# Closing layer norm of the feed-forward output: the last column piece of the upper rows shared among the tensor, scalar and vector engines

A Trainium2 kernel in raw Bass, reviewed for correctness before it was run.

## The reference

~~~python
import jax, jax.numpy as jnp
from jax import lax
import numpy as np
D_MODEL = 1024
BATCH = 1
SEQ = 256
DEPTH = 1
MEM_LEN = 256
MOBA_HEADS = D_MODEL // 128
MOBA_HEAD_DIM = 64
MOBA_WIDTH = MOBA_HEADS * MOBA_HEAD_DIM
MOBA_BLOCK = 256
MOBA_TOPK = 3
MOBA_Q_CHUNK = 32
GLA_HEADS = 4
GLA_VAL_DIM = (D_MODEL // 2) // GLA_HEADS
GLA_KEY_DIM = GLA_VAL_DIM // 2
GLA_K_WIDTH = GLA_HEADS * GLA_KEY_DIM
GLA_V_WIDTH = GLA_HEADS * GLA_VAL_DIM
GLA_GATE_RANK = 16
GLA_GATE_TEMP = 16.0
GLA_CHUNK = 64
MIX_WIDTH = MOBA_WIDTH + GLA_V_WIDTH
IN_SPLITS = (MOBA_WIDTH, MOBA_WIDTH, MOBA_WIDTH, GLA_K_WIDTH, GLA_K_WIDTH, GLA_V_WIDTH, GLA_V_WIDTH, GLA_GATE_RANK)
IN_WIDTH = 3 * MOBA_WIDTH + 2 * GLA_K_WIDTH + 2 * GLA_V_WIDTH + GLA_GATE_RANK
XATTN_HEADS = 4
XATTN_HEAD_DIM = D_MODEL // XATTN_HEADS
D_FF = 4 * D_MODEL
LN_EPS = 1e-5
RMS_EPS = 1e-6
DEEPNORM_ALPHA = (2.0 * DEPTH) ** 0.25
DEEPNORM_BETA = (8.0 * DEPTH) ** -0.25
kernel_name = "hymba_moba_gla_deepnorm_layer"
def _heads(t, n_heads):
    b, s, _ = t.shape
    return t.reshape(b, s, n_heads, -1).transpose(0, 2, 1, 3)
def _merge(t):
    b, h, s, d = t.shape
    return t.transpose(0, 2, 1, 3).reshape(b, s, h * d)
def _layer_norm(x, g, b):
    xf = x.astype(jnp.float32)
    mu = jnp.mean(xf, axis=-1, keepdims=True)
    var = jnp.mean(jnp.square(xf - mu), axis=-1, keepdims=True)
    return ((xf - mu) * lax.rsqrt(var + LN_EPS) * g + b).astype(x.dtype)
def _alibi_slopes(n_heads):
    return 2.0 ** (-8.0 * jnp.arange(1, n_heads + 1, dtype=jnp.float32) / n_heads)
def _moba(q, k, v):
    B, H, S, dh = q.shape
    s_pad = -(-S // MOBA_BLOCK) * MOBA_BLOCK
    pad = [(0, 0), (0, 0), (0, s_pad - S), (0, 0)]
    q, k, v = jnp.pad(q, pad), jnp.pad(k, pad), jnp.pad(v, pad)
    nb = s_pad // MOBA_BLOCK
    topk = min(MOBA_TOPK, nb)
    scale = dh ** -0.5
    slopes = _alibi_slopes(H)
    kb = k.reshape(B, H, nb, MOBA_BLOCK, dh)
    vb = v.reshape(B, H, nb, MOBA_BLOCK, dh)
    kmean = jnp.mean(kb.astype(jnp.float32), axis=3)
    gate = jnp.einsum('bhsd,bhnd->bhsn', q.astype(jnp.float32), kmean)
    qblk = jnp.arange(s_pad) // MOBA_BLOCK
    past = jnp.arange(nb)[None, :] < qblk[:, None]
    gate = jnp.where(past, gate, -jnp.inf)
    gval, gidx = lax.top_k(gate, topk)
    gvalid = jnp.isfinite(gval)
    bi = jnp.arange(B)[:, None, None, None]
    hi = jnp.arange(H)[None, :, None, None]
    blk_off = jnp.arange(MOBA_BLOCK)
    def chunk(c):
        t0 = c * MOBA_Q_CHUNK
        qc = lax.dynamic_slice_in_dim(q, t0, MOBA_Q_CHUNK, axis=2)
        idx = lax.dynamic_slice_in_dim(gidx, t0, MOBA_Q_CHUNK, axis=2)
        valid = lax.dynamic_slice_in_dim(gvalid, t0, MOBA_Q_CHUNK, axis=2)
        tpos = t0 + jnp.arange(MOBA_Q_CHUNK)
        blk = t0 // MOBA_BLOCK
        k_own = lax.dynamic_index_in_dim(kb, blk, axis=2, keepdims=False)
        v_own = lax.dynamic_index_in_dim(vb, blk, axis=2, keepdims=False)
        dist_own = tpos[:, None] - (blk * MOBA_BLOCK + blk_off)[None, :]
        s_own = jnp.einsum('bhqd,bhkd->bhqk', qc, k_own).astype(jnp.float32) * scale
        s_own = s_own - slopes[:, None, None] * dist_own.astype(jnp.float32)
        s_own = jnp.where(dist_own >= 0, s_own, -jnp.inf)
        k_sel = kb[bi, hi, idx]
        v_sel = vb[bi, hi, idx]
        dist_sel = tpos[:, None, None] - (idx[..., None] * MOBA_BLOCK + blk_off)
        s_sel = jnp.einsum('bhqd,bhqjkd->bhqjk', qc, k_sel).astype(jnp.float32) * scale
        s_sel = s_sel - slopes[None, :, None, None, None] * dist_sel.astype(jnp.float32)
        s_sel = jnp.where(valid[..., None], s_sel, -jnp.inf)
        s_all = jnp.concatenate([s_own, s_sel.reshape(B, H, MOBA_Q_CHUNK, topk * MOBA_BLOCK)], axis=-1)
        p = jax.nn.softmax(s_all, axis=-1).astype(v.dtype)
        p_own = p[..., :MOBA_BLOCK]
        p_sel = p[..., MOBA_BLOCK:].reshape(B, H, MOBA_Q_CHUNK, topk, MOBA_BLOCK)
        o = jnp.einsum('bhqk,bhkd->bhqd', p_own, v_own) + jnp.einsum('bhqjk,bhqjkd->bhqd', p_sel, v_sel)
        return o
    out = lax.map(chunk, jnp.arange(s_pad // MOBA_Q_CHUNK))
    out = out.transpose(1, 2, 0, 3, 4).reshape(B, H, s_pad, dh)
    return out[:, :, :S].astype(q.dtype)
def _gla(q, k, v, log_a):
    B, H, S, dk = q.shape
    dv = v.shape[-1]
    C = GLA_CHUNK
    n = S // C
    def to_chunks(t):
        return t.astype(jnp.float32).reshape(B, H, n, C, t.shape[-1]).transpose(2, 0, 1, 3, 4)
    xs = (to_chunks(q * (dk ** -0.5)), to_chunks(k), to_chunks(v), to_chunks(log_a))
    causal = jnp.tril(jnp.ones((C, C), dtype=bool))
    def step(state, inp):
        qc, kc, vc, gc = inp
        b = jnp.cumsum(gc, axis=2)
        o_inter = jnp.einsum('bhtd,bhde->bhte', qc * jnp.exp(b), state)
        diff = b[:, :, :, None, :] - b[:, :, None, :, :]
        decay = jnp.exp(jnp.where(causal[:, :, None], diff, -jnp.inf))
        attn = jnp.einsum('bhtd,bhsd,bhtsd->bhts', qc, kc, decay)
        o_intra = jnp.einsum('bhts,bhse->bhte', attn, vc)
        b_last = b[:, :, -1:, :]
        new_state = jnp.exp(b_last[:, :, 0, :])[..., None] * state + jnp.einsum('bhsd,bhse->bhde', kc * jnp.exp(b_last - b), vc)
        return new_state, o_inter + o_intra
    init = jnp.zeros((B, H, dk, dv), jnp.float32)
    _, out = lax.scan(step, init, xs)
    return out.transpose(1, 2, 0, 3, 4).reshape(B, H, S, dv)
def _hybrid_mixer(h, w_in, w_gate_up, b_gate, gla_norm_g, w_mix_o):
    proj = h @ w_in
    cuts = np.cumsum(IN_SPLITS)[:-1].tolist()
    qa, ka, va, qg, kg, vg, rg, glr = jnp.split(proj, cuts, axis=-1)
    moba_o = _merge(_moba(_heads(qa, MOBA_HEADS), _heads(ka, MOBA_HEADS), _heads(va, MOBA_HEADS)))
    log_a = jax.nn.log_sigmoid((glr @ w_gate_up + b_gate).astype(jnp.float32)) / GLA_GATE_TEMP
    o = _gla(_heads(qg, GLA_HEADS), _heads(kg, GLA_HEADS), _heads(vg, GLA_HEADS), _heads(log_a, GLA_HEADS))
    o = o * lax.rsqrt(jnp.mean(jnp.square(o), axis=-1, keepdims=True) + RMS_EPS) * gla_norm_g
    gla_o = (_merge(o) * jax.nn.silu(rg.astype(jnp.float32))).astype(h.dtype)
    mix = jnp.concatenate([moba_o, gla_o], axis=-1)
    return mix @ w_mix_o
def _mem_xattn(h, mem, w_xq, w_xkv, w_xo):
    q = _heads(h @ w_xq, XATTN_HEADS)
    k, v = jnp.split(mem @ w_xkv, 2, axis=-1)
    k, v = _heads(k, XATTN_HEADS), _heads(v, XATTN_HEADS)
    s = jnp.einsum('bhsd,bhmd->bhsm', q, k).astype(jnp.float32) * (XATTN_HEAD_DIM ** -0.5)
    p = jax.nn.softmax(s, axis=-1).astype(v.dtype)
    return _merge(jnp.einsum('bhsm,bhmd->bhsd', p, v)) @ w_xo
def _sq_relu_mlp(h, w_ff1, w_ff2):
    return jnp.square(jax.nn.relu(h @ w_ff1)) @ w_ff2
def setup_inputs(seed: int = 0) -> dict:
    key = jax.random.key(seed)
    ks = jax.random.split(key, 32)
    f32 = jnp.float32
    def nrm(k, shape, fan_in, gain=1.0):
        return jax.random.normal(k, shape, f32) * (gain * fan_in ** -0.5)
    L = DEPTH
    b = DEEPNORM_BETA
    in_gains = (1.0, 1.0, b, 1.0, 1.0, b, 1.0, 1.0)
    pieces = [nrm(ks[10 + i], (L, D_MODEL, w), D_MODEL, g) for i, (w, g) in enumerate(zip(IN_SPLITS, in_gains))]
    w_in = jnp.concatenate(pieces, axis=-1)
    xkv = jnp.concatenate([nrm(ks[20], (L, D_MODEL, D_MODEL), D_MODEL), nrm(ks[21], (L, D_MODEL, D_MODEL), D_MODEL, b)], axis=-1)
    return {
        "x": jax.random.normal(ks[0], (BATCH, SEQ, D_MODEL), f32),
        "mem": jax.random.normal(ks[1], (BATCH, MEM_LEN, D_MODEL), f32),
        "w_in": w_in,
        "w_gate_up": nrm(ks[2], (L, GLA_GATE_RANK, GLA_K_WIDTH), GLA_GATE_RANK),
        "b_gate": 0.1 * jax.random.normal(ks[3], (L, GLA_K_WIDTH), f32),
        "gla_norm_g": 1.0 + 0.02 * jax.random.normal(ks[4], (L, GLA_VAL_DIM), f32),
        "w_mix_o": nrm(ks[5], (L, MIX_WIDTH, D_MODEL), MIX_WIDTH, b),
        "ln1_g": 1.0 + 0.02 * jax.random.normal(ks[6], (L, D_MODEL), f32),
        "ln1_b": 0.02 * jax.random.normal(ks[7], (L, D_MODEL), f32),
        "w_xq": nrm(ks[8], (L, D_MODEL, D_MODEL), D_MODEL),
        "w_xkv": xkv,
        "w_xo": nrm(ks[9], (L, D_MODEL, D_MODEL), D_MODEL, b),
        "ln2_g": 1.0 + 0.02 * jax.random.normal(ks[22], (L, D_MODEL), f32),
        "ln2_b": 0.02 * jax.random.normal(ks[23], (L, D_MODEL), f32),
        "w_ff1": nrm(ks[24], (L, D_MODEL, D_FF), D_MODEL, b),
        "w_ff2": nrm(ks[25], (L, D_FF, D_MODEL), D_FF, b),
        "ln3_g": 1.0 + 0.02 * jax.random.normal(ks[26], (L, D_MODEL), f32),
        "ln3_b": 0.02 * jax.random.normal(ks[27], (L, D_MODEL), f32),
    }
def reference(x, mem, w_in, w_gate_up, b_gate, gla_norm_g, w_mix_o, ln1_g, ln1_b, w_xq, w_xkv, w_xo, ln2_g, ln2_b, w_ff1, w_ff2, ln3_g, ln3_b):
    for l in range(DEPTH):
        mix = _hybrid_mixer(x, w_in[l], w_gate_up[l], b_gate[l], gla_norm_g[l], w_mix_o[l])
        x = _layer_norm(DEEPNORM_ALPHA * x + mix, ln1_g[l], ln1_b[l])
        xa = _mem_xattn(x, mem, w_xq[l], w_xkv[l], w_xo[l])
        x = _layer_norm(DEEPNORM_ALPHA * x + xa, ln2_g[l], ln2_b[l])
        ff = _sq_relu_mlp(x, w_ff1[l], w_ff2[l])
        x = _layer_norm(DEEPNORM_ALPHA * x + ff, ln3_g[l], ln3_b[l])
    return x
_drawn_inputs = setup_inputs
def setup_inputs(seed=0):
    import zlib
    import numpy as np
    out = dict(_drawn_inputs(seed))
    spreads = {}
    factors = {'w_gate_up': 2.839,
     'b_gate': 7.089,
     'gla_norm_g': 25.296,
     'ln1_g': 2.716,
     'ln1_b': 2.861,
     'ln2_g': 7.664,
     'ln2_b': 7.863,
     'ln3_g': 7.821,
     'ln3_b': 8.73}
    for name, (base, spread) in spreads.items():
        noise = np.random.default_rng([zlib.crc32(name.encode()), seed]).standard_normal(out[name].shape)
        drawn = base * np.exp(spread * noise) if base else spread * noise
        out[name] = __import__('jax').numpy.asarray(drawn.astype(out[name].dtype))
    for name, factor in factors.items():
        out[name] = (out[name] * factor).astype(out[name].dtype)
    return out
~~~

## The kernel before

This version passed the check below.

Parts that the change does not touch are left out, as marked.

~~~python
from contextlib import ExitStack
import numpy as np
import concourse.bass as bass
from concourse import mybir
D = 1024
S = 256
P = 128
HA, DA = 8, 64
HG, DK, DV = 4, 64, 128
CHUNK = 64
RANK = 16
HX, DX = 4, 256
F = 4 * D
GATE_TEMP = 16.0
LN_EPS, RMS_EPS = 1e-5, 1e-6
ALPHA = 2.0 ** 0.25
QA, KA, VA, QG, KG, VG, RG, GL = 0, 512, 1024, 1536, 1792, 2048, 2560, 3072
LEVELS = [64, 32, 16, 8, 4, 2, 1]
SLOPES = [2.0 ** (-8.0 * (h + 1) / HA) for h in range(HA)]
MASKED = -1e36
C_ID, C_DIST, C_MASK = 0, P, P + 3 * P
N_CONST = C_MASK + len(LEVELS) * P
WARM_UP = [512] * 9
PAIRS = 16
A21, A11, A22, A12 = range(4)
KINDS = "SSSSSSSSSSSSSSSL"
S_PAIRS = [q for q in range(PAIRS) if KINDS[q] == "S"]
S_A = {"A11": 0, "A22": 1, "A12": 2, "S3": 3, "S1": 4, "S2": 5, "S4": 6}
N_RAW_A = {"S": 3, "L": 4}
N_A = {"S": 7, "L": 4}
RAW_B = {"B11": 0, "B22": 1, "B21": 2, "B12": 3, "T3": 3}
SUM_B = {"T2": 4, "T1": 5, "T4": 6}
S_PRODUCTS = {"P1": ("A11", "B11"), "P2": ("A12", "B21"), "P3": ("S4", "B22"), "P4": ("A22", "T4"),
              "P5": ("S1", "T1"), "P6": ("S2", "T2"), "P7": ("S3", "T3")}
P_BANK = {"P1": 0, "P2": 3, "P3": 2, "P4": 1, "P5": 4, "P6": 5, "P7": 6}
UP_BANK = [7, 6]
ORDER = ["P1", "P2", "P7", "P3", "P5", "P6", "P4"]
FIRST_ORDER = ["P1", "P2", "P4", "P5", "P6", "P7", "P3"]
SEED_ORDER = ["P4", "P2", "P5", "P3"]
LAST_ORDER = ["P1", "P2", "P3", "P6", "P5", "P7", "P4"]
LAST_S = S_PAIRS[-1]
LEFT_CUT = 320
ACT_PIECE = 2
OUT_PIECES = [(1, 0, 512), (0, 512, 1024), (0, 0, LEFT_CUT), (0, LEFT_CUT, 512)]
def s_rank(q):
    return S_PAIRS.index(q)
def asum_count(p):
    return sum(KINDS[v] != "L" for v in range(p + 1))
def shape_constants():
    c = np.zeros((P, N_CONST), np.float32)
    c[:, C_ID:C_ID + P] = np.eye(P)
    q, k = np.arange(P)[:, None], np.arange(S)[None, :]
    c[:, C_DIST:C_DIST + P] = np.where(k[:, :P] <= q, k[:, :P] - q, MASKED)
    c[:, C_DIST + P:C_DIST + 3 * P] = np.where(k <= q + P, k - q - P, MASKED)
    s, t = np.arange(P)[:, None], np.arange(P)[None, :]
    for n, w in enumerate(LEVELS):
        own = (s // (2 * w) == t // (2 * w)) & (s % (2 * w) < w) & (t % (2 * w) >= w)
        c[:, C_MASK + n * P:C_MASK + (n + 1) * P] = own
    return c
CHUNKS = [
    ("w_in", "cols", QG), ("w_in", "cols", QA), ("w_in", "cols", KA), ("w_in", "cols", VA),
    ("w_in", "cols", VG), ("w_in", "cols", RG),
    ("w_xkv", "cols", 0), ("w_xkv", "cols", 512), ("w_xkv", "cols", 1024),
    ("w_mix_o", "rows", 0), ("w_mix_o", "rows", 512),
# ... lines 65 to 68 left out
N_FRONT = len(CHUNKS)
C_FF1_0 = N_FRONT
MEM_CHUNK = 6
def unit(chunk, half):
    return 1 + 2 * chunk + half + (chunk >= MEM_CHUNK) + (chunk >= C_FF1_0)
MEM_UNIT = unit(MEM_CHUNK, 0) - 1
FIRST_DOWN_UNIT = unit(C_FF1_0, 0) - 1
RAW = 4
POOL_UNITS = [unit(12, 1), unit(C_FF1_0, 1)]
EARLY = 3
EARLY_LOADS = [(0, 1), (1, 2), (2, 3), (3, 4), (4, 5), (5, 6), (6, 8)]
EARLY_ROW = S + 512
EARLY_CUTS = [(0, 0, 1, 0, S), (0, 0, 1, S, S + 256), (0, 0, 1, S + 256, EARLY_ROW)]
# ... lines 82 to 84 left out
WGLR_BEHIND = 5
def early_count(k1, b):
    return 1 + [(cut[2], cut[4]) for cut in EARLY_CUTS].index((k1, b))
EARLY_LEAVES = [3, 6, 8]
# ... lines 89 to 94 left out
FF_UNITS = [("up", 2), ("up", 3), ("down", 1)]
# ... lines 96 to 101 left out
FRONT_FILLS = (
# ... lines 103 to 118 left out
FILL = {}
for _name, _bank in FRONT_FILLS:
    FILL[_name] = (_bank, sum(b == _bank for b, _ in FILL.values()))
CHUNK_END = {0: "kg1", 1: "qa3", 2: "ka3", 3: "va1", 4: "vg1", 5: "rg1", 6: "xk11", 7: "xk31", 8: "xv01",
             10: "mo11", 11: "xv11", 12: "xq11", 13: "xq31", 15: "xo11", C_FF1_0: "hid1"}
ROWS_END = {9: 1, 14: 2}
def build(nc, x, lead, memT, w_in, w_glr, w_gate_up, b_gate, gla_norm_g, w_mix_o, ln1_g, ln1_b, w_xq, w_xkv,
          w_xo, ln2_g, ln2_b, w_ff1, w_ff2, ln3_g, ln3_b, consts, out):
    f32, f32r, i32 = mybir.dt.float32, mybir.dt.float32r, mybir.dt.int32
    ALU, ACT, AX = mybir.AluOpType, mybir.ActivationFunctionType, mybir.AxisListType
# ... lines 129 to 131 left out
    with ctx:
        def sb(name, shape, dt=f32):
            return ctx.enter_context(nc.sbuf_tensor(name, shape, dt))
        def sem(name):
            return ctx.enter_context(nc.semaphore(name))
# ... lines 137 to 143 left out
        X = sb("X", [P, 2, D])
# ... lines 145 to 168 left out
        with ExitStack() as first:
            const = first.enter_context(nc.sbuf_tensor("const", [P, N_CONST], f32))
            probs = first.enter_context(nc.sbuf_tensor("probs", [P, HA * 384], f32))
            probsT = first.enter_context(nc.sbuf_tensor("probsT", [P, HA * 384], f32))
            qk = first.enter_context(nc.sbuf_tensor("qk", [P, 2048], f32))
            values = first.enter_context(nc.sbuf_tensor("values", [P, 2048], f32))
            gla = first.enter_context(nc.sbuf_tensor("gla", [P, 2560], f32))
            att = first.enter_context(nc.sbuf_tensor("att", [P, 1536], f32))
            reset = first.enter_context(nc.sbuf_tensor("reset", [P, 512], f32))
            qkdiag = first.enter_context(nc.sbuf_tensor("qkdiag", [P, 512], f32))
# ... lines 179 to 187 left out
        def shared(name, a, b):
            return again[:, at[name] + a:at[name] + b]
        ident = const[:, C_ID:C_ID + P]
        qaT = qk[:, 0:1024].rearrange("p (m s) -> p m s", m=4)
        kaT = qk[:, 1024:2048].rearrange("p (m s) -> p m s", m=4)
# ... lines 193 to 213 left out
            + [memv[:, m, c * 512:(c + 1) * 512] for c in range(2) for m in range(2)]
        mem_lo_pieces = [shared("probs", 512 * h, 512 * h + 512) for h in range(HX)] \
            + [shared("probsT", m * D + c * 512, m * D + (c + 1) * 512) for c in range(2) for m in range(2)]
        cq_hi, cq_lo = shared("values", 0, 2048).rearrange("p (m s) -> p m s", m=8), actB_lo
        cprobsT_hi = shared("gla", 0, 2048).rearrange("p (h m s) -> p h m s", h=HX, m=2)
        cprobsT_lo = actB_hi[:].rearrange("p (h m) s -> p h m s", h=HX)
        yT_half = qk[:, 0:512].rearrange("p (m s) -> p m s", m=4)
        emptied_by = [v.rearrange("p (b n) -> p b n", b=2) for v in (const[:, 384:1408], probs[:, 2048:3072])]
        emptied = emptied_by[0]
        hidden = [qk[:, 1024 * b:1024 * (b + 1)] for b in range(2)]
        hidden_parts = qk[:, :].rearrange("p (b n) -> p b n", b=2)[:, :, 0:512]\
            .rearrange("p b (m t s) -> p b m t s", m=2, t=2)
        flatB = actB[:].rearrange("p r k s -> p (r k s)")
        blocks = [flatB[:, 0:1792], flatB[:, 1792:3584], shared("probsT", 0, 1792)]
        sums_w = probs[:, 0:2048]
        down_hi = [again[:, at["values"]:at["values"] + 3584], w_hi[:, 0].rearrange("p h n -> p (h n)")[:, 0:3584]]
        down_lo = [again[:, at["values"] + 3584:at["values"] + 7168],
                   w_lo[:, 0].rearrange("p h n -> p (h n)")[:, 0:3584]]
        first_product = emptied[:, 0, :]
        first_and_sixth, with_fifth, with_seventh = [sums_w[:, n * 512:(n + 1) * 512] for n in range(1, 4)]
        rows_difference = with_seventh
        mean_diag, minus_ident = sums_w[:, 0:P], sums_w[:, P:2 * P]
        lev_q = [v[:, :].rearrange("p (a r s) -> p a r s", a=4, r=2) for v in (reset, qkdiag)]
        wglr_split = shared("probs", 0, 1024).rearrange("p (k n) -> p k n", k=8)
        wglr_parts = wglr_split.rearrange("p k (r h n) -> p k r h n", r=4, h=2)
        wglr_thrice = wglr[:].unsqueeze(2).to_broadcast([P, 8, 3, RANK])
        def level_mask(n):
            return const[:, C_MASK + n * P:C_MASK + (n + 1) * P].bitcast(i32)
        bank = [ctx.enter_context(nc.psum_tensor(f"bank{b}", [P, 512], f32)) for b in range(8)]
        bank_full = [sem(f"bank_full{b}") for b in range(8)]
        bank_free = [sem(f"bank_free{b}") for b in range(8)]
        raw_in = [sem(f"raw_in{r}") for r in range(RAW)]
        hi_done = sem("hi_done")
        lo_done = sem("lo_done")
        early_in = [sem(f"early_in{n}") for n in range(len(EARLY_LOADS))]
        wglr_zeroed, wglr_hi, wglr_lo = map(sem, ("wglr_zeroed", "wglr_hi", "wglr_lo"))
        wgu_hi, wgu_lo, glr_hi = map(sem, ("wgu_hi", "wgu_lo", "glr_hi"))
        early_hi, early_lo, first_x_hi = sem("early_hi"), sem("early_lo"), sem("first_x_hi")
        pool_lo = sem("pool_lo")
        rows_used = sem("rows_used")
        wglr_in, wgu_in, const_in, masks_in = map(sem, ("wglr_in", "wgu_in", "const_in", "masks_in"))
        small_in, x_in = sem("small_in"), sem("x_in")
        ln_in = [sem(f"ln_in{n}") for n in range(3)]
# ... lines 257 to 267 left out
        ssq_done, meansq_done, rms_done, glao_done = map(sem, ("ssq_done", "meansq_done", "rms_done", "glao_done"))
        var_done, rstd_done, ln_done = map(sem, ("var_done", "rstd_done", "ln_done"))
        seeded = sem("seeded")
        yT_lo = sem("yT_lo")
        xT_hi = sem("xT_hi")
        cneg_done, cexp_done, cprob_done = map(sem, ("cneg_done", "cexp_done", "cprob_done"))
        mem_hi, mem_lo, mem_sum = sem("mem_hi"), sem("mem_lo"), sem("mem_sum")
        cq_hi_done, cT_hi_done = sem("cq_hi_done"), sem("cT_hi_done")
        cross_hi = sem("cross_hi")
        sq_done = sem("sq_done")
        up_hi, up_lo, up_full, up_free = map(sem, ("up_hi", "up_lo", "up_full", "up_free"))
        down_raw_hi, down_raw_lo = sem("down_raw_hi"), sem("down_raw_lo")
        t3_in = [sem(f"t3_in{r}") for r in range(2)]
        t2_made, t1_t4_made, wsum_hi, wsum_lo = map(sem, ("t2_made", "t1_t4_made", "wsum_hi", "wsum_lo"))
        halves_added, relu_done, hidden_done, asum_made = map(sem, ("halves_added", "relu_done", "hidden_done", "asum_made"))
        a_hi, a_lo = sem("a_hi"), sem("a_lo")
        difference_made = sem("difference_made")
        first_a_hi, first_a_lo = sem("first_a_hi"), sem("first_a_lo")
        pair_used, product_done, p1_copied, corner_done = map(sem, ("pair_used", "product_done", "p1_copied", "corner_done"))
        corner_full, corner_mid = sem("corner_full"), sem("corner_mid")
        corner_stats_done = sem("corner_stats_done")
        minus_ident_made, mean_made, mean_diag_made = map(sem, ("minus_ident_made", "mean_made", "mean_diag_made"))
        left_by_gamma, left_centred = sem("left_by_gamma"), sem("left_centred")
        eps_set, root_warm, deviation_made = map(sem, ("eps_set", "root_warm", "deviation_made"))
        shift_done, right_scaled = sem("shift_done"), sem("right_scaled")
        right_by_gamma, right_normed = sem("right_by_gamma"), sem("right_normed")
        s3_s1_made, s2_made = sem("s3_s1_made"), sem("s2_made")
        def wait_full(eng, name):
            b, before = FILL[name]
            eng.wait_ge(bank_full[b], before + 1)
            return bank[b]
        def freed(name):
            return bank_free[FILL[name][0]]
        def wait_out(eng, name):
            b, before = FILL[name]
            eng.wait_ge(bank_free[b], before + 1)
        def wait_lo(eng, u):
            if u < EARLY:
                eng.wait_ge(early_lo, early_count(EARLY_LEAVES[u], EARLY_ROW))
            elif u in POOL_UNITS:
                eng.wait_ge(pool_lo, 2 * POOL_UNITS.index(u) + 2)
            else:
                eng.wait_ge(lo_done, lo_count(u))
        block_home = {}
        for n in range(2):
            block_home[f"qg{n}"] = (qgT[:, n * S:(n + 1) * S], DK ** -0.5)
# ... lines 314 to 324 left out
        def half_view(u):
            return raw[:, u % RAW, :]
        ln3_rows = half_view(ff_unit("up", PAIRS - 1))
        first_half_lo = sem("first_half_lo")
        block = ctx.enter_context(nc.Block())
        @block.sync
        def _(sp):
# ... lines 332 to 372 left out
            load(unit(C_FF1_0, 0), w_ff1[0], 4)
            sp.wait_ge(ln_done, 4)
            load_ln(1)
            load(unit(C_FF1_0, 1), w_ff1[1], 4)
# ... lines 377 to 396 left out
            sp.wait_ge(up_lo, PAIRS - 2)
            sp.dma_start(ln3_rows[:, 0:D], ln3_g.partition_broadcast(P)).then_inc(ln_in[2], 16)
            sp.dma_start(ln3_rows[:, D:2 * D], ln3_b.partition_broadcast(P)).then_inc(ln_in[2], 16)
            for n, (t, a, b) in enumerate(OUT_PIECES):
                if n == ACT_PIECE:
                    continue
                sp.wait_ge(ln_done, 8 + n + 1)
                sp.dma_start(out[t * P:(t + 1) * P, a:b], X[:, t, a:b]).then_inc(out_done, 16)
            sp.wait_ge(out_done, 16 * len(OUT_PIECES) + 16)
        @block.gpsimd
        def _(pool):
# ... lines 408 to 477 left out
            inverse_root(0, 1, 1)
            pool.wait_ge(ln_done, 4)
            for half in range(2):
                lo_half(unit(12, 1), half)
# ... lines 482 to 499 left out
            pool.wait_ge(rstd_done, 5)
            pool.tensor_scalar(crec[:, 0:1], mv[:, 2, 1, 0:1], rstd[:, 2, 1, :], -1.0, ALU.mult, ALU.mult).then_inc(shift_done, 1)
            right = X[:, 1, 512:1024]
            pool.wait_ge(ln_in[2], 32)
            pool.wait_ge(right_scaled, 1)
            pool.tensor_tensor(right, right, ln3_rows[:, 512:1024], ALU.mult).then_inc(right_by_gamma, 1)
            pool.wait_ge(right_by_gamma, 1)
            pool.tensor_tensor(right, right, ln3_rows[:, D + 512:2 * D], ALU.add).then_inc(right_normed, 1)
        @block.scalar
        def _(act):
# ... lines 510 to 518 left out
            def hi_half(c, half):
                hi(unit(c, half), w_hi[:, c % 2, half, :], c)
            def evacuate(name, dst, scale=None):
                b = wait_full(act, name)
                if scale is None:
                    return act.copy(dst, b[:, :]).then_inc(freed(name), 1)
                return act.mul(dst, b[:, :], scale).then_inc(freed(name), 1)
            def right(name):
                b = wait_full(act, name)
# ... lines 528 to 530 left out
                else:
                    act.mul(dst, b[:, S:2 * S], scale).then_inc(right_done, 1)
            act.wait_ge(half_done, 1)
            act.copy(diag[:], minus_half[:])
# ... lines 535 to 545 left out
            wait_full(act, "glr")
            act.copy(glrT[:], bank[4][0:6 * RANK, 0:S]).then_inc(glr_hi, 1)
            right("qg0")
            hi_half(1, 1)
# ... lines 550 to 556 left out
            act.wait_ge(zabs_done, 1)
            act.activation(zabs, zabs, ACT.Exp, scale=-1.0).then_inc(act_link, 1)
            act.wait_ge(act_link, 1)
            act.activation(zabs, zabs, ACT.Ln, bias=1.0).then_inc(softplus_done, 1)
# ... lines 561 to 598 left out
            def exp_r(t):
                b = wait_full(act, f"rg{t}")
                act.activation(sg[:, t, :], b[:, :], ACT.Exp, scale=-1.0).then_inc(expr_done, 1)
            exp_r(0)
            for h in range(4, 8):
# ... lines 604 to 619 left out
            def decay(n):
                act.wait_ge(expo_done, n + 1)
                act.activation(expo[n % 2], expo[n % 2], ACT.Exp, scale=1.0 / GATE_TEMP).then_inc(decay_done, 1)
            def memk(h, m):
                evacuate(f"xk{h}{m}", memk_halves[h][:, m].rearrange("p h s -> p (h s)"))
# ... lines 625 to 731 left out
            def seed_cross(t):
                act.wait_ge(ln_done, 2 * t + 2)
                for c in range(2):
                    wait_out(act, ("xq11", "xq20", "xq21", "xq30")[2 * t + c])
# ... lines 736 to 772 left out
            def wsum_high(q):
# ... lines 774 to 781 left out
                elif q >= 2:
                    act.wait_ge(pair_used, q - 1)
                act.copy(down_hi[q % 2][:, 2048:3584], sums_w[:, 0:1536]).then_inc(wsum_hi, 1)
            def empty(p, m):
                n = 2 * (p - 2) + m
                act.wait_ge(up_full, n + 1)
                if p >= 4:
                    act.wait_ge(relu_done, p - 3)
                act.copy(emptied_by[p % 2][:, m], bank[UP_BANK[n] if n < 2 else 7][:, :]).then_inc(up_free, 1)
            def square(p):
                act.wait_ge(halves_added, p - 1)
# ... lines 793 to 812 left out
            def first_relu(t):
                wait_full(act, f"hid{t}")
                act.activation(emptied[:, t], bank[FILL[f"hid{t}"][0]][:, :], ACT.Relu).then_inc(freed(f"hid{t}"), 1)
            def seed_product(name, src, scale=ALPHA):
                act.mul(bank[P_BANK[name]][:, :], src, scale).then_inc(seeded, 1)
            def first_hidden(t):
                b = wait_full(act, f"ht{t}")
# ... lines 820 to 835 left out
            first_relu(0)
            act.wait_ge(ln_done, 8)
            seed_product("P4", X[:, 0, 512:1024], -ALPHA)
            first_relu(1)
# ... lines 840 to 857 left out
                empty(q + 2, 0)
                down_high(q + 1)
                wsum_high(q + 1)
                hidden_high(q + 1)
                empty(q + 2, 1)
            square(LAST_S + 1)
            hidden_high(LAST_S + 1)
            act.wait_ge(relu_done, LAST_S - 1)
            act.wait_ge(product_done, 1)
            act.copy(first_product, bank[P_BANK["P1"]][:, :]).then_inc(p1_copied, 1)
            act.wait_ge(eps_set, 1)
            act.activation(root_of[:, 1:2], root_of[:, 2:3], ACT.Sqrt).then_inc(root_warm, 1)
            act.wait_ge(shift_done, 1)
            act.wait_ge(corner_full, 1)
            right = X[:, 1, 512:1024]
            act.activation(right, bank[P_BANK["P2"]][:, :], ACT.Identity, bias=crec[:, 0:1], scale=rstd[:, 2, 1, :])\
                .then_inc(right_scaled, 1)
            act.wait_ge(mean_made, 1)
            act.wait_ge(minus_ident_made, 1)
            act.activation(mean_diag, minus_ident, ACT.Identity, scale=mv[:, 2, 0, 0:1]).then_inc(mean_diag_made, 1)
            act.activation(vareps[:, 2, 0, :], mv[:, 2, 0, 1:2], ACT.Sqrt, bias=root_of[:, 0:1]).then_inc(deviation_made, 1)
            act.wait_ge(right_normed, 1)
            act.dma_start(out[P:2 * P, 512:1024], right).then_inc(out_done, 16)
            t, a, b = OUT_PIECES[ACT_PIECE]
            act.wait_ge(ln_done, 8 + ACT_PIECE + 1)
            act.dma_start(out[t * P:(t + 1) * P, a:b], X[:, t, a:b]).then_inc(out_done, 16)
        @block.vector
        def _(dve):
            chain = [0]
            def link(ins):
                chain[0] += 1
                ins.then_inc(dve_link, 1)
                dve.wait_ge(dve_link, chain[0])
            def lo(u, dst, hi_part):
                dve.wait_ge(hi_done, hi_count(u))
                dve.tensor_tensor(dst, half_view(u), hi_part.bitcast(f32), ALU.subtract).then_inc(lo_done, 1)
            def lo_half(c, half):
                lo(unit(c, half), w_lo[:, c % 2, half, :], w_hi[:, c % 2, half, :])
            flat = "p a s -> p (a s)"
            dve.wait_ge(early_in[0], 16)
            dve.tensor_copy(actA_hi[:, 0:1, :], early_raw[:, 0:1, 0:S]).then_inc(first_x_hi, 1)
            for n, (load, k0, k1, a, b) in enumerate(EARLY_CUTS):
                if n == 0:
                    dve.wait_ge(first_x_hi, 1)
                else:
                    dve.wait_ge(early_hi, n)
# ... lines 904 to 909 left out
            def left(name):
                b = wait_full(dve, name)
                dve.wait_ge(right_done, block_order.index(name) + 1)
                dst, scale = block_home[name]
                if scale is None:
                    dve.tensor_tensor(dst, b[:, 0:S], dst, ALU.add).then_inc(freed(name), 1)
                else:
                    dve.scalar_tensor_tensor(dst, b[:, 0:S], scale, dst, ALU.mult, ALU.add).then_inc(freed(name), 1)
            low_rows = slice(2 * RANK, 4 * RANK)
            b = wait_full(dve, "glr")
# ... lines 920 to 943 left out
            dve.wait_ge(softplus_done, 1)
            link(dve.scalar_tensor_tensor(zlin, zlin, 0.0, zabs, ALU.min, ALU.subtract))
            dve.wait_ge(reset_done, 1)
            dve.tensor_tensor_scan(cum, reset[:], zlin, 0.0, ALU.mult, ALU.add).then_inc(cum_done, 1)
# ... lines 948 to 1114 left out
            def normalize(n, t, banks):
                dve.wait_ge(dve_link, chain[0])
                link(dve.bn_aggr(mv[:, n, t, :], stats[:, n, t, :, :].rearrange("p c k -> p (c k)")))
                dve.tensor_scalar(vareps[:, n, t, :], mv[:, n, t, 1:2], LN_EPS, None, ALU.add).then_inc(var_done, 1)
                dve.wait_ge(ln_in[n], 32)
                cols = [slice(c * 512, (c + 1) * 512) for c in range(2)]
# ... lines 1121 to 1125 left out
                for v, c, (_, full, free) in zip(kept, cols, banks):
                    dve.wait_ge(free, full[1])
                    dve.scalar_tensor_tensor(X[:, t, c], v, rstd[:, n, t, :], lnb[:, c],
                                             ALU.mult, ALU.add).then_inc(ln_done, 1)
            def layer_norm(n, t, banks):
                for c in range(2):
# ... lines 1132 to 1194 left out
            def t2_sum(q):
# ... lines 1196 to 1199 left out
                else:
                    dve.wait_ge(wsum_lo, r)
                dve.tensor_tensor(sums_w[:, 0:512], w[:, 1536:2048], w[:, 0:512], ALU.subtract).then_inc(t2_made, 1)
            def t1_t4_sums(q):
                r, w = s_rank(q), half_view(ff_unit("down", q))
# ... lines 1205 to 1356 left out
            def product(name):
                dve.wait_ge(product_done, LAST_ORDER.index(name) + 1)
                return bank[P_BANK[name]][:, :]
            hidden_low(LAST_S + 1)
            dve.wait_ge(wsum_lo, len(S_PAIRS))
            dve.tensor_scalar(minus_ident, ident, -1.0, None, ALU.mult).then_inc(minus_ident_made, 1)
            b = product("P2")
            dve.wait_ge(p1_copied, 1)
            dve.tensor_tensor(b, b, first_product, ALU.add).then_inc(corner_done, 1)
            link(dve.tensor_tensor(first_and_sixth, product("P6"), first_product, ALU.add))
            link(dve.tensor_tensor(with_fifth, product("P5"), first_and_sixth, ALU.add))
            b = product("P3")
            dve.tensor_tensor(b, b, with_fifth, ALU.add).then_inc(corner_done, 1)
            link(dve.tensor_tensor(with_seventh, product("P7"), first_and_sixth, ALU.add))
            dve.tensor_tensor(bank[P_BANK["P7"]][:, :], product("P5"), with_seventh, ALU.add).then_inc(corner_done, 1)
            def corner_stats(n, t, c, name):
                dve.wait_ge(corner_full, n + 1)
                dve.bn_stats(stats[:, 2, t, c, :], bank[P_BANK[name]][:, :]).then_inc(corner_stats_done, 1)
            def centred(t, a, b, name):
                v = bank[P_BANK[name]][:, a % 512:a % 512 + b - a]
                dve.scalar_tensor_tensor(v, v, mv[:, 2, t, 0:1], ln3_rows[:, a:b],
                                         ALU.subtract, ALU.mult).then_inc(corner_mid, 1)
            def scaled(t, a, b, name):
                v = bank[P_BANK[name]][:, a % 512:a % 512 + b - a]
                dve.scalar_tensor_tensor(X[:, t, a:b], v, rstd[:, 2, t, :], ln3_rows[:, D + a:D + b],
                                         ALU.mult, ALU.add).then_inc(ln_done, 1)
            corner_stats(0, 1, 1, "P2")
            corner_stats(1, 1, 0, "P3")
            dve.wait_ge(corner_stats_done, 2)
            link(dve.bn_aggr(mv[:, 2, 1, :], stats[:, 2, 1, :, :].rearrange("p c k -> p (c k)")))
            dve.tensor_scalar(vareps[:, 2, 1, :], mv[:, 2, 1, 1:2], LN_EPS, None, ALU.add).then_inc(var_done, 1)
            dve.wait_ge(ln_in[2], 32)
            centred(1, 0, 512, "P3")
            b = product("P4")
            dve.tensor_tensor(b, with_seventh, b, ALU.subtract).then_inc(corner_done, 1)
            dve.wait_ge(rstd_done, 5)
            dve.wait_ge(corner_mid, 1)
            scaled(1, 0, 512, "P3")
            corner_stats(2, 0, 0, "P7")
            b = bank[P_BANK["P7"]][:, :]
            dve.tensor_tensor(b, b, ln3_rows[:, 0:512], ALU.mult).then_inc(left_by_gamma, 1)
            corner_stats(3, 0, 1, "P4")
            dve.wait_ge(corner_stats_done, 4)
            dve.bn_aggr(mv[:, 2, 0, :], stats[:, 2, 0, :, :].rearrange("p c k -> p (c k)")).then_inc(mean_made, 1)
            dve.wait_ge(mean_made, 1)
            centred(0, 512, 1024, "P4")
            dve.wait_ge(deviation_made, 1)
            link(dve.reciprocal(rstd[:, 2, 0, :], vareps[:, 2, 0, :]))
            dve.wait_ge(corner_mid, 2)
            scaled(0, 512, 1024, "P4")
            dve.wait_ge(left_centred, 1)
            scaled(0, 0, LEFT_CUT, "P7")
            scaled(0, LEFT_CUT, 512, "P7")
        @block.tensor
        def _(pe):
            def begin(name):
                b, before = FILL[name]
                if before:
                    pe.wait_ge(bank_free[b], before)
                return bank[b]
            def full(name):
                return bank_full[FILL[name][0]]
            def three(dst, stat, mov, start, stop, on=False):
                pe.matmul(dst, stat[0], mov[0], start=start, stop=False, skip_group_check=on)
                pe.matmul(dst, stat[0], mov[1], start=False, stop=False, skip_group_check=on)
                return pe.matmul(dst, stat[1], mov[0], start=False, stop=stop, skip_group_check=on)
            def turn(dst, src, first):
                return pe.matmul(dst, src, ident, start=first, stop=True, is_transpose=True, skip_group_check=True)
            def weight(c, k, a, b):
                return [w[:, c % 2, k // 4, (k % 4) * 512 + a:(k % 4) * 512 + b] for w in (w_hi, w_lo)]
            def weight_rows(c, k, a, b):
                return [w[:, c % 2, k // 2, (k % 2) * 1024 + a:(k % 2) * 1024 + b] for w in (w_hi, w_lo)]
            A, B = (actA_hi, actA_lo), (actB_hi, actB_lo)
            def tokens(c, t, src, name, between={}):
# ... lines 1431 to 1438 left out
            def rows(c, part, src, names, base, seeds, between={}):
                for t in range(2):
                    for n in range(2):
                        b = bank[FILL[names[2 * t + n]][0]]
                        if part == 0:
                            pe.wait_ge(seeded, seeds + 2 * t + n + 1)
                        for k in range(4):
# ... lines 1446 to 1449 left out
                            i = three(b[:, :], [a[:, base + k, t * P:(t + 1) * P] for a in src],
                                      weight_rows(c, k, n * 512, (n + 1) * 512), False, part == 1 and k == 3, on=True)
                        if part == 1:
                            i.then_inc(full(names[2 * t + n]), 1)
# ... lines 1454 to 1456 left out
            for n in WARM_UP:
                pe.matmul(bank[7][:, 0:n], ones[:, 0:P], ones[:, 0:n], start=True, stop=True)
            def wait_hi(u):
                pe.wait_ge(hi_done, hi_count(u))
            def high(c, dst, k, m, act=actA):
                pe.matmul(dst[:, :].rearrange("p (h s) -> p h s", h=2), weight(c, k, m * P, (m + 1) * P)[0],
                          act[:, :, k, :], start=k == 0, stop=False, skip_group_check=True)
            def low(c, dst, k, m, act=actA):
                return pe.matmul(dst[:, S:2 * S], weight(c, k, m * P, (m + 1) * P)[1], act[:, 0, k, :],
                                 start=False, stop=k == 7, skip_group_check=True)
            first_names = ["qg0", "qg1", "kg0", "kg1"]
            banks = [begin(name) for name in first_names]
            b = begin("glr")
            def low_rank(a):
                pe.wait_ge(wglr_lo, 1)
                pe.wait_ge(early_lo, early_count(a + 4, S))
                for k in range(a, a + 4):
                    pe.matmul(b[:, 0:S], wglr_split[:, k, :], actA_hi[:, k, :], start=k == 0, stop=False)
                    i = pe.matmul(b[:, 0:S], wglr_split[:, k, :], actA_lo[:, k, :], start=False, stop=k == 7)
                if a == 4:
# ... lines 1477 to 1657 left out
            def transpose_x(n, t, name, halves=(0, 1)):
                for c in halves:
                    b = begin(f"{name}{t}{c}")
                    pe.wait_ge(ln_done, 4 * n + 2 * t + c + 1)
                    for m in range(4):
                        i = turn(b[:, m * P:(m + 1) * P], X[:, t, (4 * c + m) * P:(4 * c + m + 1) * P], m == 0)
# ... lines 1664 to 1770 left out
            def multiply(q, names):
                first = q == S_PAIRS[0]
                for name in names:
                    a, b = S_PRODUCTS[name]
                    stat, mov = operands(q, a, b)
                    if first and name in SEED_ORDER:
                        pe.wait_ge(seeded, 8 + SEED_ORDER.index(name) + 1)
                    fresh = first and name in ("P1", "P6", "P7")
                    if fresh and name == "P7":
                        pe.wait_ge(up_free, 2)
                    elif fresh:
                        wait_out(pe, "hid0" if name == "P1" else "ht1")
                    i = three(bank[P_BANK[name]][:, :], stat, mov, fresh, False, on=True)
                    if q == LAST_S:
                        i.then_inc(product_done, 1)
# ... lines 1786 to 1801 left out
            for q in (LAST_S - 1, LAST_S):
                multiply(q, ["P7"])
            def corner(n):
                name, t, c = [("P2", 1, 1), ("P3", 1, 0), ("P7", 0, 0), ("P4", 0, 1)][n]
                pe.wait_ge(corner_done, n + 1)
                pe.wait_ge(a_lo, PAIRS)
                pe.wait_ge(up_lo, PAIRS - 1)
                a = blocks[(PAIRS - 1) % 3]
                for m in range(2):
                    block_at = (2 * m + t) * P
                    mov = [v[:, 1, 0, m * 1024 + c * 512:m * 1024 + (c + 1) * 512] for v in (w_hi, w_lo)]
                    i = three(bank[P_BANK[name]][:, :], [a[:, at0 + block_at:at0 + block_at + P] for at0 in (0, 896)],
                              mov, False, m == 1, on=True)
                i.then_inc(corner_full, 1)
            corner(0)
            corner(1)
            for q in (LAST_S - 1, LAST_S):
                multiply(q, ["P4"])
            corner(2)
            corner(3)
            pe.wait_ge(left_by_gamma, 1)
            pe.wait_ge(mean_diag_made, 1)
            pe.wait_ge(ln_in[2], 32)
            pe.matmul(bank[P_BANK["P7"]][:, :], mean_diag, ln3_rows[:, 0:512], start=False, stop=True,
                      skip_group_check=True).then_inc(left_centred, 1)
def kernel(**inputs):
    import concourse.bacc as bacc
    from concourse.bass_utils import run_bass_kernel_spmd
    names = ["x", "lead", "memT", "w_in", "w_glr", "w_gate_up", "b_gate", "gla_norm_g", "w_mix_o", "ln1_g", "ln1_b",
             "w_xq", "w_xkv", "w_xo", "ln2_g", "ln2_b", "w_ff1", "w_ff2", "ln3_g", "ln3_b"]
    laid = {n: np.asarray(a)[0] for n, a in inputs.items()}
    laid["b_gate"] = laid["b_gate"].reshape(2, P).T
    laid["memT"] = laid["mem"].T
    lead = np.concatenate([laid["x"].T, laid["w_in"][:, QG:QG + 512]], axis=1)
    laid["lead"] = lead.reshape(8, P, EARLY_ROW).transpose(1, 0, 2).reshape(P, 8 * EARLY_ROW)
    laid["w_glr"] = laid["w_in"][:, GL:GL + RANK].reshape(8, P, RANK).transpose(1, 0, 2).reshape(P, 8 * RANK)
    w1, w2 = laid["w_ff1"], laid["w_ff2"]
    first = w1[:, 0:512].reshape(2, 4, P, 512).transpose(0, 2, 1, 3).reshape(2, P, 2048)
    rest = w1[:, 512:].reshape(8, P, PAIRS - 2, 256).transpose(2, 1, 0, 3).reshape(PAIRS - 2, P, 2048)
    laid["w_ff1"] = np.concatenate([first, rest], axis=0)
    down = w2.reshape(PAIRS, 2, P, 2, 512).transpose(0, 2, 1, 3, 4)
    pieces = np.stack([down[:, :, 0, 1], down[:, :, 1, 0], down[:, :, 1, 1], down[:, :, 0, 0]], axis=2)
    pieces[PAIRS - 1] = down[PAIRS - 1].reshape(P, 4, 512)
    laid["w_ff2"] = pieces.reshape(PAIRS, P, 2048)
    arrays = {f"in_{n}": np.ascontiguousarray(laid[n]) for n in names}
    arrays["in_consts"] = shape_constants()
    nc = bacc.Bacc("TRN2", target_bir_lowering=False, num_devices=1)
    args = {n: nc.dram_tensor(f"in_{n}", arrays[f"in_{n}"].shape, mybir.dt.float32, kind="ExternalInput").ap()
            for n in names + ["consts"]}
    out = nc.dram_tensor("out", (S, D), mybir.dt.float32, kind="ExternalOutput").ap()
# ... lines 1852 to 1855 left out
~~~

## The change

The change shortens the kernel's tail. The last output piece (rows 0 to 127, columns 320 to 511) used to be the vector engine's final operation. Now the tensor engine adds deviation times beta into the bank through a diagonal matrix, so the piece needs only one multiplication by the inverse deviation. The scalar engine does that multiplication and sends the piece out itself, while the vector engine finishes columns 0 to 319.

~~~diff
--- before.py
+++ after.py
@@ -39,9 +39,9 @@
 SEED_ORDER = ["P4", "P2", "P5", "P3"]
 LAST_ORDER = ["P1", "P2", "P3", "P6", "P5", "P7", "P4"]
 LAST_S = S_PAIRS[-1]
 LEFT_CUT = 320
-ACT_PIECE = 2
+ACT_PIECE = 3
 OUT_PIECES = [(1, 0, 512), (0, 512, 1024), (0, 0, LEFT_CUT), (0, LEFT_CUT, 512)]
 def s_rank(q):
     return S_PAIRS.index(q)
 def asum_count(p):
@@ -231,9 +231,9 @@
                    w_lo[:, 0].rearrange("p h n -> p (h n)")[:, 0:3584]]
         first_product = emptied[:, 0, :]
         first_and_sixth, with_fifth, with_seventh = [sums_w[:, n * 512:(n + 1) * 512] for n in range(1, 4)]
         rows_difference = with_seventh
-        mean_diag, minus_ident = sums_w[:, 0:P], sums_w[:, P:2 * P]
+        mean_diag, minus_ident, deviation_diag = [sums_w[:, n * P:(n + 1) * P] for n in range(3)]
         lev_q = [v[:, :].rearrange("p (a r s) -> p a r s", a=4, r=2) for v in (reset, qkdiag)]
         wglr_split = shared("probs", 0, 1024).rearrange("p (k n) -> p k n", k=8)
         wglr_parts = wglr_split.rearrange("p k (r h n) -> p k r h n", r=4, h=2)
         wglr_thrice = wglr[:].unsqueeze(2).to_broadcast([P, 8, 3, RANK])
@@ -288,8 +288,10 @@
         corner_stats_done = sem("corner_stats_done")
         minus_ident_made, mean_made, mean_diag_made = map(sem, ("minus_ident_made", "mean_made", "mean_diag_made"))
         left_by_gamma, left_centred = sem("left_by_gamma"), sem("left_centred")
         eps_set, root_warm, deviation_made = map(sem, ("eps_set", "root_warm", "deviation_made"))
+        deviation_diag_made, beta_added = sem("deviation_diag_made"), sem("beta_added")
+        inverse_made, left_scaled = sem("inverse_made"), sem("left_scaled")
         shift_done, right_scaled = sem("shift_done"), sem("right_scaled")
         right_by_gamma, right_normed = sem("right_by_gamma"), sem("right_normed")
         s3_s1_made, s2_made = sem("s3_s1_made"), sem("s2_made")
         def wait_full(eng, name):
@@ -875,12 +877,18 @@
             act.wait_ge(mean_made, 1)
             act.wait_ge(minus_ident_made, 1)
             act.activation(mean_diag, minus_ident, ACT.Identity, scale=mv[:, 2, 0, 0:1]).then_inc(mean_diag_made, 1)
             act.activation(vareps[:, 2, 0, :], mv[:, 2, 0, 1:2], ACT.Sqrt, bias=root_of[:, 0:1]).then_inc(deviation_made, 1)
+            act.wait_ge(deviation_made, 1)
+            act.activation(deviation_diag, ident, ACT.Identity, scale=vareps[:, 2, 0, :]).then_inc(deviation_diag_made, 1)
             act.wait_ge(right_normed, 1)
             act.dma_start(out[P:2 * P, 512:1024], right).then_inc(out_done, 16)
             t, a, b = OUT_PIECES[ACT_PIECE]
-            act.wait_ge(ln_done, 8 + ACT_PIECE + 1)
+            act.wait_ge(inverse_made, 1)
+            act.wait_ge(beta_added, 1)
+            act.activation(X[:, t, a:b], bank[P_BANK["P7"]][:, a:b], ACT.Identity, scale=rstd[:, 2, 0, :])\
+                .then_inc(left_scaled, 1)
+            act.wait_ge(left_scaled, 1)
             act.dma_start(out[t * P:(t + 1) * P, a:b], X[:, t, a:b]).then_inc(out_done, 16)
         @block.vector
         def _(dve):
             chain = [0]
@@ -1400,14 +1408,14 @@
             dve.bn_aggr(mv[:, 2, 0, :], stats[:, 2, 0, :, :].rearrange("p c k -> p (c k)")).then_inc(mean_made, 1)
             dve.wait_ge(mean_made, 1)
             centred(0, 512, 1024, "P4")
             dve.wait_ge(deviation_made, 1)
-            link(dve.reciprocal(rstd[:, 2, 0, :], vareps[:, 2, 0, :]))
+            dve.reciprocal(rstd[:, 2, 0, :], vareps[:, 2, 0, :]).then_inc(inverse_made, 1)
+            dve.wait_ge(inverse_made, 1)
             dve.wait_ge(corner_mid, 2)
             scaled(0, 512, 1024, "P4")
             dve.wait_ge(left_centred, 1)
             scaled(0, 0, LEFT_CUT, "P7")
-            scaled(0, LEFT_CUT, 512, "P7")
         @block.tensor
         def _(pe):
             def begin(name):
                 b, before = FILL[name]
@@ -1823,8 +1831,11 @@
             pe.wait_ge(mean_diag_made, 1)
             pe.wait_ge(ln_in[2], 32)
             pe.matmul(bank[P_BANK["P7"]][:, :], mean_diag, ln3_rows[:, 0:512], start=False, stop=True,
                       skip_group_check=True).then_inc(left_centred, 1)
+            pe.wait_ge(deviation_diag_made, 1)
+            pe.matmul(bank[P_BANK["P7"]][:, LEFT_CUT:512], deviation_diag, ln3_rows[:, D + LEFT_CUT:D + 512],
+                      start=False, stop=True, skip_group_check=True).then_inc(beta_added, 1)
 def kernel(**inputs):
     import concourse.bacc as bacc
     from concourse.bass_utils import run_bass_kernel_spmd
     names = ["x", "lead", "memT", "w_in", "w_glr", "w_gate_up", "b_gate", "gla_norm_g", "w_mix_o", "ln1_g", "ln1_b",
~~~

## The check

The check is the build for the chip, then a run in the instruction-level simulator with its race detector on. The run must end, and the outputs must be finite and agree with the reference within bounds. The ways it can end:

A. it passes
B. a data race: two accesses to the same memory (SBUF, PSUM or DRAM) that nothing orders, a PSUM bank conflict among them
C. a semaphore race: a wait that different increments can meet, or an increment or clear that is not ordered with a wait and can change what the wait sees
D. deadlock or hang: instructions wait on each other for ever, whether the build finds the cycle, the simulator stops, or the run times out
E. NaN or inf turns up in an output or on the way
F. wrong values: finite, but they differ from the reference by more than the check allows
G. a read of memory that was never written or still holds another tile's data, or an access out of bounds
H. the build refuses the kernel: no space, an operand or instruction that the hardware rules do not allow, or a check of the builder such as low-precision accumulation
I. the chip stops the program with an error

## The review, before the run

**PSUM bank of "P7" (bank 6), the riskiest place.** Before the change, after `left_centred`, only the vector engine touched this bank: two `scaled` calls in program order. Now three engines use it in the same stretch.

- The tensor engine writes columns 320:512 with the `deviation_diag` matmul. It waits only on `deviation_diag_made`, a scalar-engine event.
- The vector engine reads columns 0:320 in `scaled(0, 0, LEFT_CUT, "P7")`. It waits only on `dve.wait_ge(left_centred, 1)`, which comes from the earlier mean matmul.
- The scalar engine reads columns 320:512 after `inverse_made` and `beta_added`.

The scalar read is ordered after the second matmul by `beta_added`. Nothing orders the vector read against either of the others. The vector engine never waits on `beta_added` or `left_scaled`. The tensor and scalar engines never wait on `ln_done` 11.

The columns are disjoint, but all 128 partitions and the same 2 KiB bank are involved. The Trainium skill's page "PSUM — Partial Sum Buffer" says two engines must not access one bank and quadrant together, disjoint columns and read against read included.

Rough timing, taking T as `deviation_made`:

- The scalar engine builds the diagonal in about 0.3 to 0.4 µs. The fp32 matmul of 192 columns then follows, ending perhaps near T+0.8 µs.
- The vector engine does a tiny reciprocal and the 512-column `scaled(0, 512, 1024, "P4")`, roughly 0.65 µs. It therefore starts on P7 near T+0.85 µs and stays there about 0.45 µs.
- The scalar read starts when `beta_added` arrives, if `right_normed` has come by then. It falls inside or beside the vector read.

Overlap is therefore the expected case, and running the two in parallel is the point of the change. A detector that works by ordering alone would see the tensor write against the vector read whatever the timing.

**Accumulation.** The new matmul has `start=False`. The earlier P7 matmuls wrote all 512 columns, so the written-bits are set. The mean matmul already accumulated after an earlier `stop=True` and after a vector write. Safe.

**Algebra.** The bank holds (v − mean)·gamma, then + deviation·beta. Multiplying by 1/deviation gives the layer norm. Both new operands are fp32, like `mean_diag`. Safe.

**`deviation_diag` storage.** It is `sums_w[:, 256:384]`, beside `minus_ident` and below `first_and_sixth`, which starts at 512. Earlier readers of this space are closed off: the scalar engine waits on `minus_ident_made`, which the vector engine raises after `wait_ge(wsum_lo, len(S_PAIRS))`. Safe.

**`vareps` and `rstd`.** `deviation_made` guards both the scalar engine's own reuse and the reciprocal. `inverse_made` guards the vector and scalar uses of `rstd[:, 2, 0, :]`. Safe.

**Counts.** `ln_done` now ends at 11. SP waits for 9, 10 and 11 for pieces 0, 1 and 2 and skips piece 3. `out_done` gets three increments of 16 from SP and two from the scalar queue. That is 80, which equals `16 * len(OUT_PIECES) + 16`. The removed `link` lowers `chain[0]` together with its increment. Safe.

**X and the output DMA.** The scalar engine writes X columns 320:512 of row block 0 and waits on `left_scaled` before its DMA. SP reads columns 0:320. Earlier readers of X lie well before `mean_made` and `beta_added`. Safe.

**Deadlock.** The diagonal is built before the scalar engine waits on `right_normed`. That wait needs only the earlier `right_scaled`, pool work and loads. No cycle.

**Build.** Shapes are [128,128] by [128,192] into one bank. The `activation` form with a per-partition scale is already used. Four semaphores are added.

The place that deserves the least trust is bank 6 after `left_centred`. What stays open is whether the detector judges by bank or by byte: by byte, everything is ordered.

Chances: A 0.36, B 0.56, C 0.01, D 0.02, E 0.005, F 0.015, G 0.01, H 0.015, I 0.005.

Forecast: B.

## The result

The version failed with a data race.

~~~text
PsumBankConflict: PSUM bank conflict (core 0): DVE READ(bank6) and the earlier PE WRITE(bank6) both use PSUM bank 6, partitions 0-31, and nothing orders them: the earlier instruction is PE instruction #2012 and engine DVE is only synchronized with PE instructions through #2011. Two engines may not access one 2048-byte PSUM bank within the same 32-partition quadrant at the same time, reads included and whether or not their bytes overlap (here partitions 0-127 on PE and 0-127 on DVE): the bank is one single-ported RAM per partition and the hardware does not arbitrate. On trn2 the NEFF runs to completion and NRT reports TRAINIUM_NC_ERROR_TYPE_PSUM_COLLISION (NRT_EXEC_COMPLETED_WITH_ERR, code 1004), a colliding read can return corrupted data and a colliding Activation or DVE write is mostly dropped; measured for every pairing of a PE write, an Activation read or write and a DVE read or write in one block, clean across quadrants and across banks. Order the two with a semaphore wait, or put them on different banks. (neuron-cc's scheduler fences such pairs, in a pass concourse does not run; Tile serializes the accesses to each PSUM bank.)
Prior Instruction I-4670 :  PE Matmult wait:S[deviation_diag_made]>=1 out=[dt.float32@bank6_set+320:[[512, 128], [1, 192]]] in=[dt.float32@raw_set+5440:[[8192, 128], [1, 192]], dt.float32@probs_set+256:[[3072, 128], [1, 128]]] start_tensor_calc=False stop_tensor_calc=True tile_size=(128, 128) tile_position=(0, 0)  update:S[beta_added]++1
Current Instruction I-2109 : DVE TensorScalarPtr wait:S[left_centred]>=1 out=[dt.float32@X_set:[[2048, 128], [1, 320]]] in=[dt.float32@bank6_set:[[512, 128], [1, 320]], dt.float32@rstd_set+4:[[6, 128], [1, 1]], dt.float32@raw_set+5120:[[8192, 128], [1, 320]]] op0=AluOpType.mult reverse0=False op1=AluOpType.add reverse1=False apply_transpose=False is_tensor_scalar_addr=False is_scalar_tensor_tensor=True is_tensor_tensor_scan=False negate_second_output=False  update:S[ln_done]++1
~~~

## The repair

A later version passed the same check. Against the failing version:

~~~diff
--- before.py
+++ after.py
@@ -35,18 +35,19 @@
 P_BANK = {"P1": 0, "P2": 3, "P3": 2, "P4": 1, "P5": 4, "P6": 5, "P7": 6}
 UP_BANK = [7, 6]
 ORDER = ["P1", "P2", "P7", "P3", "P5", "P6", "P4"]
 FIRST_ORDER = ["P1", "P2", "P4", "P5", "P6", "P7", "P3"]
 SEED_ORDER = ["P4", "P2", "P5", "P3"]
 LAST_ORDER = ["P1", "P2", "P3", "P6", "P5", "P7", "P4"]
 LAST_S = S_PAIRS[-1]
 LEFT_CUT = 320
 ACT_PIECE = 3
+LEFT_BANKS = [("P7", 0, LEFT_CUT), ("P1", LEFT_CUT, 512)]
 OUT_PIECES = [(1, 0, 512), (0, 512, 1024), (0, 0, LEFT_CUT), (0, LEFT_CUT, 512)]
 def s_rank(q):
     return S_PAIRS.index(q)
 def asum_count(p):
     return sum(KINDS[v] != "L" for v in range(p + 1))
 def shape_constants():
     c = np.zeros((P, N_CONST), np.float32)
     c[:, C_ID:C_ID + P] = np.eye(P)
     q, k = np.arange(P)[:, None], np.arange(S)[None, :]
@@ -879,19 +880,19 @@
             act.activation(mean_diag, minus_ident, ACT.Identity, scale=mv[:, 2, 0, 0:1]).then_inc(mean_diag_made, 1)
             act.activation(vareps[:, 2, 0, :], mv[:, 2, 0, 1:2], ACT.Sqrt, bias=root_of[:, 0:1]).then_inc(deviation_made, 1)
             act.wait_ge(deviation_made, 1)
             act.activation(deviation_diag, ident, ACT.Identity, scale=vareps[:, 2, 0, :]).then_inc(deviation_diag_made, 1)
             act.wait_ge(right_normed, 1)
             act.dma_start(out[P:2 * P, 512:1024], right).then_inc(out_done, 16)
             t, a, b = OUT_PIECES[ACT_PIECE]
             act.wait_ge(inverse_made, 1)
             act.wait_ge(beta_added, 1)
-            act.activation(X[:, t, a:b], bank[P_BANK["P7"]][:, a:b], ACT.Identity, scale=rstd[:, 2, 0, :])\
+            act.activation(X[:, t, a:b], bank[P_BANK["P1"]][:, a:b], ACT.Identity, scale=rstd[:, 2, 0, :])\
                 .then_inc(left_scaled, 1)
             act.wait_ge(left_scaled, 1)
             act.dma_start(out[t * P:(t + 1) * P, a:b], X[:, t, a:b]).then_inc(out_done, 16)
         @block.vector
         def _(dve):
             chain = [0]
             def link(ins):
                 chain[0] += 1
                 ins.then_inc(dve_link, 1)
@@ -1395,20 +1396,23 @@
             dve.tensor_scalar(vareps[:, 2, 1, :], mv[:, 2, 1, 1:2], LN_EPS, None, ALU.add).then_inc(var_done, 1)
             dve.wait_ge(ln_in[2], 32)
             centred(1, 0, 512, "P3")
             b = product("P4")
             dve.tensor_tensor(b, with_seventh, b, ALU.subtract).then_inc(corner_done, 1)
             dve.wait_ge(rstd_done, 5)
             dve.wait_ge(corner_mid, 1)
             scaled(1, 0, 512, "P3")
             corner_stats(2, 0, 0, "P7")
-            b = bank[P_BANK["P7"]][:, :]
-            dve.tensor_tensor(b, b, ln3_rows[:, 0:512], ALU.mult).then_inc(left_by_gamma, 1)
+            for name, a, b in reversed(LEFT_BANKS):
+                if name == "P7":
+                    dve.wait_ge(corner_stats_done, 3)
+                dve.tensor_tensor(bank[P_BANK[name]][:, a:b], bank[P_BANK["P7"]][:, a:b], ln3_rows[:, a:b], ALU.mult)\
+                    .then_inc(left_by_gamma, 1)
             corner_stats(3, 0, 1, "P4")
             dve.wait_ge(corner_stats_done, 4)
             dve.bn_aggr(mv[:, 2, 0, :], stats[:, 2, 0, :, :].rearrange("p c k -> p (c k)")).then_inc(mean_made, 1)
             dve.wait_ge(mean_made, 1)
             centred(0, 512, 1024, "P4")
             dve.wait_ge(deviation_made, 1)
             dve.reciprocal(rstd[:, 2, 0, :], vareps[:, 2, 0, :]).then_inc(inverse_made, 1)
             dve.wait_ge(inverse_made, 1)
             dve.wait_ge(corner_mid, 2)
@@ -1821,25 +1825,26 @@
                     i = three(bank[P_BANK[name]][:, :], [a[:, at0 + block_at:at0 + block_at + P] for at0 in (0, 896)],
                               mov, False, m == 1, on=True)
                 i.then_inc(corner_full, 1)
             corner(0)
             corner(1)
             for q in (LAST_S - 1, LAST_S):
                 multiply(q, ["P4"])
             corner(2)
             corner(3)
-            pe.wait_ge(left_by_gamma, 1)
+            pe.wait_ge(left_by_gamma, 2)
             pe.wait_ge(mean_diag_made, 1)
             pe.wait_ge(ln_in[2], 32)
-            pe.matmul(bank[P_BANK["P7"]][:, :], mean_diag, ln3_rows[:, 0:512], start=False, stop=True,
-                      skip_group_check=True).then_inc(left_centred, 1)
+            for name, a, b in LEFT_BANKS:
+                pe.matmul(bank[P_BANK[name]][:, a:b], mean_diag, ln3_rows[:, a:b], start=False, stop=name == "P7",
+                          skip_group_check=True).then_inc(left_centred, 1)
             pe.wait_ge(deviation_diag_made, 1)
-            pe.matmul(bank[P_BANK["P7"]][:, LEFT_CUT:512], deviation_diag, ln3_rows[:, D + LEFT_CUT:D + 512],
+            pe.matmul(bank[P_BANK["P1"]][:, LEFT_CUT:512], deviation_diag, ln3_rows[:, D + LEFT_CUT:D + 512],
                       start=False, stop=True, skip_group_check=True).then_inc(beta_added, 1)
 def kernel(**inputs):
     import concourse.bacc as bacc
     from concourse.bass_utils import run_bass_kernel_spmd
     names = ["x", "lead", "memT", "w_in", "w_glr", "w_gate_up", "b_gate", "gla_norm_g", "w_mix_o", "ln1_g", "ln1_b",
              "w_xq", "w_xkv", "w_xo", "ln2_g", "ln2_b", "w_ff1", "w_ff2", "ln3_g", "ln3_b"]
     laid = {n: np.asarray(a)[0] for n, a in inputs.items()}
     laid["b_gate"] = laid["b_gate"].reshape(2, P).T
     laid["memT"] = laid["mem"].T
~~~

## Which parts matter

Each of these was run through the same check:

- only the part of the repair at lines 44 to 44 (from `OUT_PIECES = [(1, 0, 512), (0, 512, 1024), (0, 0, LEFT_CUT), (0, LEFT_`) of the failing version: failed with a data race, as before
- only the part of the repair at lines 888 to 888 (from `act.activation(X[:, t, a:b], bank[P_BANK["P7"]][:, a:b], ACT.Identity,`) of the failing version: failed with a data race, as before
- the repair without its part at lines 888 to 888 (from `act.activation(X[:, t, a:b], bank[P_BANK["P7"]][:, a:b], ACT.Identity,`) of the failing version: failed with a data race ("PsumBankConflict: PSUM bank conflict (core 0): Activation READ(bank6) and the earlier DVE READ(bank6) both use PSUM bank 6, partitions 0-31, and nothing orders them: the earlier instruction is DVE instruction #450 and engine Activation is only synchronized with DVE instructions through #448. Two engines may not access one 2048-byte PSUM bank within the same 32-partition quadrant at the same time, reads included and whether or not their bytes overlap (here partitions 0-127 on DVE and 0-127 on Activation): the bank is one single-ported RAM per partition an")
- the repair without its part at lines 1404 to 1405 (from `b = bank[P_BANK["P7"]][:, :]`) of the failing version: deadlocked ("DeadlockException: Deadlock detected! / simulate(): machine quiescent with 7 timeline(s) still parked — deadlock: /   core 0 I-1176: parked on SemWait { wait: SyncWait { sync_type: semaphore, id: 232, ant_name: Some("beta_added"), wait_mode: sem_ge_imm, wait_value: Some(1), wait_reg: None }, receive_overhead_ns: 8 }")
- the repair without its part at lines 1830 to 1836 (from `pe.wait_ge(left_by_gamma, 1)`) of the failing version: failed with a data race, as before

## Why

The fault is that three engines use PSUM bank 6 (`P_BANK["P7"]`) after the mean matmul, and the signals order only some pairs.

On the tensor engine, the matmul with `mean_diag` raises `left_centred`. The new matmul into `bank[P_BANK["P7"]][:, LEFT_CUT:512]` comes next and waits on `deviation_diag_made` alone. On the vector engine, `scaled(0, 0, LEFT_CUT, "P7")` waits on `dve.wait_ge(left_centred, 1)` and then reads columns 0 to 319 of the same bank.

The value 1 of `left_centred` proves only that the first of these matmuls is done. The vector engine waits on nothing raised by the second, and the second waits on nothing raised by that vector read. The message says this in numbers: the write is PE instruction #2012, and the vector engine is synchronized only through #2011. Its printed access patterns confirm the pair: an output at `bank6_set+320` of 192 columns, and an input at `bank6_set` of 320 columns. The columns are disjoint, but the rule is per bank and 32-partition quadrant.

Before the change the bank had one user from `left_centred` on, the vector engine, so the gap did not exist.

A second unordered pair lies in the same change. The scalar engine reads columns 320 to 511 after `inverse_made` and `beta_added`. `inverse_made` is raised by the reciprocal, which precedes both remaining `scaled` calls on the vector engine. Nothing tells the scalar engine that the vector read of P7 is over.

The repair moves the scalar engine's piece to bank 0 (`P1`):

- Two vector multiplications by gamma write columns 320 to 511 into bank 0 and columns 0 to 319 in place in bank 6.
- The mean matmul is split the same way, P7 first, so `left_centred` at 1 still releases the vector read.
- The beta matmul and the scalar read both use bank 0.

After the first split matmul, bank 6 again has the vector engine alone. Bank 0 runs along a chain: vector write, `left_by_gamma` at 2, tensor writes, `beta_added`, scalar read. Its old contents were taken by the copy to `first_product`, which the vector engine had already awaited through `p1_copied`. This cures the conflict; it does not merely silence the checker.

The runs of parts separate the pieces:

- Line 44 alone, or line 888 alone, leaves the same race. The first only defines `LEFT_BANKS`; the second leaves the tensor write in bank 6.
- Without the part at 1830 to 1836 the race stays as before, because the tensor engine still writes bank 6.
- Without line 888 the tensor/vector pair is gone and the second one appears: Activation READ against DVE READ on bank 6. The distance from #448 to #450 fits the reciprocal and the two `scaled` calls after it.
- Without the part at 1404 to 1405 the run deadlocks. The vector engine raises `left_by_gamma` once, the tensor engine waits for 2 ahead of both matmul groups, and so `beta_added`, for which a later wait stands on the scalar engine, never comes. This shows that the parts depend on each other; it says nothing of the race.

No run isolates the added `dve.wait_ge(corner_stats_done, 3)` or the flag `stop=name == "P7"`. Neither takes part in the reported pair. Keeping one bank, with the vector read waiting on `beta_added` and the scalar read waiting on that vector read, would also order the accesses, at the cost of the overlap the change sought (not run).

## On a chip

Yes, if the accesses coincide: the Trainium skill's "PSUM — Partial Sum Buffer" reports, measured on trn2, that such pairs raise a collision error (status 1004) and that colliding reads mostly return wrong data, disjoint columns included. Whether these particular instructions overlap in time on a chip was not run.

## The review in hindsight

The forecast was right, and for the right pair. The deciding step was to list every user of bank 6 after `left_centred` and then ask which semaphore each waits on: "Nothing orders the vector read against either of the others." Both halves held. The tool reported the tensor write against the vector read, and the run without line 888 showed the scalar read against the vector read.

One weakness is real. The review kept 0.36 for a pass because it left open "whether the detector judges by bank or by byte". The page it cited makes the bank and quadrant the unit on the hardware, disjoint columns included, and the check's own list counts a PSUM bank conflict among the data races, so little room was left for a byte-wise reading. The timing estimate was not needed: missing order was enough.

## What to carry to other kernels

When work on one PSUM bank is split among engines by columns, the split does not separate the accesses: on trn2 any two accesses by different engines to one bank and quadrant must be ordered, directly or through a chain of signals, reads against reads included. After adding a matmul behind an existing one, check each wait on the older matmul's semaphore, since that count says nothing of the new write. For parallel work, give the moved piece its own bank, and move its writers and its reader together. Check too that the bank's old contents have been read, and that its written-bits are set wherever a matmul is to add onto a vector write, since vector writes do not set them.
